# Two transformer layers: pooling and attention mixing, then squared-ReLU feed-forward

A Trainium2 kernel in raw Bass, and a series of changes to it. Each change is traced through the code, then its result is given.

The kernel runs two layers over 256 tokens of width 2048, and every large product is made from fp32 operands split into a high and a low float32r part, with three matmuls per k-tile. SP streams weights in half units of four pairs into the four slots of `raw`, ACT copies them to `w_hi`, and the vector engine subtracts to make `w_lo`; `raw_loaded`, `hi_made` and `lo_made` count these steps, and `w_used` counts the pairs that PE has finished with. In the middle feed-forward groups, down units 1 to 3 treat odd pairs differently: ACT writes the negated high part into `w_lo`, and an accumulating DMA issued from the GpSimd queue adds the weight, with `neg_made` ordering the two and `lo_landed` holding PE until the sum has landed. For those pairs the vector engine only waits for `neg_made` and raises `lo_made` with a small copy into `seen`, so that the pair count stays in step. The results of most weight units are taken out of two accumulator banks under `acc_done`, `w_used` and `acc_free`, and GpSimd also makes the reciprocal roots and applies the post-norm gains.

## The inputs

The reference program's inputs, by name, type and shape:

~~~text
x: float32 [1, 256, 2048]
positions: int32 [1, 256]
g_mix_pre: float32 [2, 2048]
w_in: float32 [2, 2048, 4096]
g_attn_out: float32 [2, 1024]
w_pool: float32 [2, 4, 256, 256]
pool_scale: float32 [2, 1024]
g_pool_out: float32 [2, 1024]
w_out: float32 [2, 2048, 2048]
g_mix_post: float32 [2, 2048]
g_ffn_pre: float32 [2, 2048]
w_up: float32 [2, 2048, 8192]
w_down: float32 [2, 8192, 2048]
g_ffn_post: float32 [2, 2048]
~~~

## The kernel

This version passes the check below. Parts that the changes do not touch are left out, as marked.

~~~python
import numpy as np
import concourse.bass as bass
from concourse import mybir
F32 = mybir.dt.float32
F32R = mybir.dt.float32r
I32 = mybir.dt.int32
ALU = mybir.AluOpType
ACT = mybir.ActivationFunctionType
AX = mybir.AxisListType
P = 128
D = 2048
SEQ = 256
DEPTH = 2
T = SEQ // P
HALF_W = D // 2
HEADS = HALF_W // 128
WINDOWS = (2, 4, 8, 16)
GROUP = HALF_W // len(WINDOWS)
D_FF = 4 * D
ROPE = 32
THETA = 500000.0
EPS = 1e-6
NEG_BIG = -1e30
CH = 512
KT = D // P
PAIRS = 4
FF_GROUPS = D_FF // D
UNITS_A = 8
CHUNKS = D // CH
HU_B1 = 2 * UNITS_A
HU_B2 = HU_B1 + CHUNKS
HU_F = HU_B2 + CHUNKS
HU_GROUP = 4 * CHUNKS
HU_LAYER = HU_F + FF_GROUPS * HU_GROUP
ACC_B1 = UNITS_A
ACC_B2 = ACC_B1 + CHUNKS
ACC_F = ACC_B2 + CHUNKS
ACC_LAYER = ACC_F + FF_GROUPS * 2 * CHUNKS
TB_Y = 4
TB_QK = 6
TB_H2 = 14
TB_F = 18
TB_LAYER = TB_F + FF_GROUPS * CHUNKS
XG_Y = 8
XG_O = 12
XG_H2 = 16
XG_LAYER = 24
SQ_Y = 8
SQ_B2 = 10
SQ_H2 = 18
SQ_F = 26
SQ_LAYER = 34
RS_X1, RS_P, RS_A, RS_POST1, RS_X2, RS_POST2 = 0, 2, 3, 4, 6, 8
RS_LAYER = 10
COL_X1, COL_P, COL_A, COL_POST1, COL_X2, COL_POST2 = 0, 2, 4, 6, 8, 10
G_MIX, G_FFN, G_ATTN, G_POOL, G_LAYER = 0, 16, 32, 40, 48
Y_ORDER = [(0, 0), (1, 0), (0, 1), (1, 1)]
def mix_order(t, c):
    return 4 * (c // 2) + 2 * t + c % 2
def ff_order(t, c):
    return 2 * c + t
BAND = P + max(WINDOWS) // 2
BAND_AT = SEQ - BAND
RING = 2 * PAIRS
RAW = PAIRS
XG_SLOTS = 2
T_INIT = 2 * CHUNKS
def trunc_bits(v, bits):
    m, e = np.frexp(v)
    return float(np.ldexp(np.trunc(np.ldexp(m, bits)), int(e) - bits))
def build(nc, x_in, positions, g_mix_pre, w_in, g_attn_out, w_pool, pool_scale, g_pool_out,
          w_out, g_mix_post, g_ffn_pre, w_up, w_down, g_ffn_post, out):
    top = [((nc.sbuf_base + 31) // 32) * 32]
    def region(nbytes):
        at = top[0]
        top[0] += (nbytes + 31) // 32 * 32
        assert top[0] <= nc.sbuf_usable_end, top[0]
        return at
    def at(name, shape, dtype, offset):
        return nc.alloc_sbuf_tensor_at(name, shape, dtype, offset=offset)
    def own(name, shape, dtype=F32):
        return at(name, shape, dtype, region(4 * int(np.prod(shape[1:]))))
# ... lines 83 to 125 left out
    pos_i = own("pos_i", [P, T], I32)
    ss_x = own("ss_x", [P, T, CHUNKS])
    ss_post = own("ss_post", [P, T, CHUNKS])
    ss_p = own("ss_p", [P, T])
    mean_sq = own("mean_sq", [P, 12])
    rstd = own("rstd", [P, 12])
    neg_max = own("neg_max", [P, HEADS, T])
    den = own("den", [P, HEADS, T])
    rden = own("rden", [P, HEADS, T])
    minus_half = own("minus_half", [P, 2])
    ones = own("ones", [P, 1])
    warm = own("warm", [P, 1])
    seen = own("seen", [P, 4])
    rt = [own(f"rt{n}", [P, T, ROPE // 2]) for n in range(6)]
    rt_i = own("rt_i", [P, T, ROPE // 2], I32)
    pos_f = own("pos_f", [P, T])
    freq = own("freq", [P, ROPE // 2])
    acc_bank = [nc.alloc_psum_tensor(f"acc_bank{t}", [P, CH], F32) for t in range(T)]
    t_bank = [nc.alloc_psum_tensor(f"t_bank{n}", [P, CH], F32) for n in range(2)]
    s_bank = [nc.alloc_psum_tensor(f"s_bank{n}", [P, CH], F32) for n in range(2)]
    o_bank = nc.alloc_psum_tensor("o_bank", [P, CH], F32)
    ssa_bank = nc.alloc_psum_tensor("ssa_bank", [P, CH], F32)
    sem = nc.alloc_semaphore
    gains_loaded, others_loaded, pos_loaded = (sem("gains_loaded"), sem("others_loaded"),
                                               sem("pos_loaded"))
# ... lines 151 to 155 left out
    stored = sem("stored")
    hi_made, lo_made, w_used = sem("hi_made"), sem("lo_made"), sem("w_used")
    acc_done = sem("acc_done")
    acc_free = [sem(f"acc_free{t}") for t in range(T)]
# ... lines 160 to 166 left out
    setup_done, gains_turned, gains_ready, gain_ready = (sem("setup_done"), sem("gains_turned"),
                                                         sem("gains_ready"), sem("gain_ready"))
    ident_made, table_step, band_ready, bias_ready = (sem("ident_made"), sem("table_step"),
                                                      sem("band_ready"), sem("bias_ready"))
    angle_ready, rope_table_ready = sem("angle_ready"), sem("rope_table_ready")
    pooled_done, pooled_ready, y_done, y_ready = (sem("pooled_done"), sem("pooled_ready"),
                                                  sem("y_done"), sem("y_ready"))
    rope_step = sem("rope_step")
    s_done, score_ready, max_ready = sem("s_done"), sem("score_ready"), sem("max_ready")
    exp_done, rden_ready, prob_ready = sem("exp_done"), sem("rden_ready"), sem("prob_ready")
    o_done, o_squared, o_summed = sem("o_done"), sem("o_squared"), sem("o_summed")
    ssa_done = sem("ssa_done")
    neg_made = sem("neg_made")
    lo_landed = [sem(f"lo_landed{n}") for n in range(4)]
    def h_cols(t):
        return slice(t * P, (t + 1) * P)
    def c_cols(c):
        return slice(c * CH, (c + 1) * CH)
    ld = bass.ds
    def f_out(dst, u, t):
        return dst[:, ld(u * 4, 4), h_cols(t)]
    def result_stands(eng, t, result, hu):
        if t == 0:
            eng.wait_ge(acc_done, result + 1)
        else:
            eng.wait_ge(w_used, RING + PAIRS * hu + PAIRS)
    def summed_unit(l, g, c):
        return (l * (FF_GROUPS - 2) + g - 1) * (CHUNKS - 1) + c - 1
    with nc.Block() as block:
        @block.sync
        def _(sp):
# ... lines 198 to 200 left out
            sp.dma_start(x[:, 0, 0:D // 2], x_rows[0][:, 0:D // 2]).then_inc(x_loaded[0], 16)
            def load_half(w, l, row, col, hu):
                for p in range(PAIRS):
                    sp.wait_ge(lo_made, hu * PAIRS + p + 1)
                    src = w[ld(l, 1), ld(row + p * 2 * P, 2 * P), ld(col, CH)]
                    sp.dma_start(raw[:, p, :].rearrange("p (k c) -> p k c", k=2),
                                 src.rearrange("a (k p) c -> p (a k) c", p=P)
                                 ).then_inc(raw_loaded[p], 16)
            def load_unit(w, l, row, col, hu):
                load_half(w, l, row, col, hu)
                load_half(w, l, row + HALF_W, col, hu + 1)
            def load_post_row(g, l):
                src = g[ld(l, 1), :].to_broadcast([P, D])
                sp.dma_start(post_row[:, :], src).then_inc(post_row_loaded, 16)
            def load_group(l, g):
                hu = l * HU_LAYER + HU_F + g * HU_GROUP
                with sp.Fori(0, CHUNKS) as u:
                    load_unit(w_up, l, 0, g * D + u * CH, hu + u * 2)
                with sp.Fori(0, CHUNKS) as c:
                    load_unit(w_down, l, g * D, c * CH, hu + 2 * CHUNKS + c * 2)
# ... lines 221 to 244 left out
            for t in range(T):
                for c in range(CHUNKS):
                    sp.wait_ge(x_ready, 16 * DEPTH + t * CHUNKS + c + 1)
                    sp.dma_start(out_rows[t][:, c_cols(c)], x[:, t, c_cols(c)]).then_inc(stored, 16)
            sp.wait_ge(stored, 16 * T * CHUNKS)
        @block.tensor
        def _(pe):
            def pair(t, p, hu, half, hi, lo, k0, bank, first, last, result):
                slot = half * PAIRS + p
                begin, end = first and p == 0, last and p == PAIRS - 1
                if begin:
                    pe.wait_ge(acc_free[t], result + 1)
                if t == 0:
                    pe.wait_ge(lo_made, hu * PAIRS + p + 1 + RAW)
                for k in range(2):
                    kt = k0 + 2 * p + k
                    xh, xl = hi[:, kt, h_cols(t)], lo[:, kt, h_cols(t)]
                    wh = w_hi[:, slot, c_cols(k)]
                    wl = w_lo[:, slot, c_cols(k)]
                    pe.matmul(bank[:, :], xh, wh, start=begin and k == 0, stop=False)
                    pe.matmul(bank[:, :], xh, wl, start=False, stop=False)
                    mm = pe.matmul(bank[:, :], xl, wh, start=False, stop=end and k == 1)
                if t == 1:
                    mm.then_inc(w_used, 1)
                elif end:
                    mm.then_inc(acc_done, 1)
            def lo_by_dma(l, g, c):
                def before(n, p):
                    if n < 2 and p % 2:
                        pe.wait_ge(lo_landed[2 * n + p // 2], 16 * summed_unit(l, g, c) + 16)
                return before
            def unit(hu, result, hi, lo, before=None):
                for n in range(4):
                    t, half = n // 2, n % 2
                    for p in range(PAIRS):
                        if before is not None:
                            before(n, p)
                        pair(t, p, hu + half, half, hi, lo, 8 * half, acc_bank[t],
                             half == 0, half == 1, result)
            def h_turns(l, h, which):
                for i in which:
                    t, c = i // CHUNKS, i % CHUNKS
                    pe.wait_ge(x_ready, l * 16 + 8 * h + i + 1)
                    if i >= 2:
                        pe.wait_ge(xg_ready, l * XG_LAYER + (0, XG_H2)[h] + i - 1)
                    for j in range(4):
                        tr = pe.transpose(t_bank[i % 2][:, h_cols(j)],
                                          x[:, t, c * CH + j * P:c * CH + (j + 1) * P],
                                          ident[:, :])
                    tr.then_inc(tb_done[i % 2], 1)
            def h_first_unit(l, h):
                def before(n, p):
                    if (n, p) == (1, 1):
                        h_turns(l, h, (4, 5))
                    if (n, p) == (2, 1):
                        h_turns(l, h, (6, 7))
                    if p % 2 == 0:
                        pe.wait_ge(st_lo, XG_SLOTS + l * XG_LAYER + (0, XG_H2)[h]
                                   + 2 * n + p // 2 + 1)
                return before
# ... lines 305 to 316 left out
            with pe.Fori(0, DEPTH) as l:
# ... lines 318 to 350 left out
                def y_turn(i):
                    t, c = Y_ORDER[i]
                    pe.wait_ge(y_ready, l * 4 + 2 * c + 2)
                    if i >= 2:
                        pe.wait_ge(xg_ready, l * XG_LAYER + XG_Y + i - 1)
                    for j in range(4):
                        tr = pe.transpose(t_bank[i % 2][:, h_cols(j)],
                                          y[:, c, t, h_cols(j)], ident[:, :])
                    tr.then_inc(tb_done[i % 2], 1)
# ... lines 360 to 386 left out
                def turn_probs(c):
                    for e in range(2):
                        pe.wait_ge(prob_ready, l * HEADS + 2 * c + e + 1)
                        pe.wait_ge(tb_free[e], l * 8 + 2 * c + 1)
                        for kt in range(T):
                            for t in range(T):
                                tr = pe.transpose(
                                    t_bank[e][:, kt * SEQ + t * P:kt * SEQ + (t + 1) * P],
                                    probs[:, e, t, h_cols(kt)], ident[:, :])
                        tr.then_inc(tb_done[e], 1)
# ... lines 397 to 479 left out
                def turn_f(g, u, t):
                    pe.wait_ge(f_ready, l * 32 + g * 8 + u * 2 + t + 1)
                    pe.wait_ge(flo_made, l * 32 + g * 8 + u * 2 + t + 1)
                    for j in range(4):
                        tr = pe.transpose(t_bank[t][:, h_cols(j)], act_f[:, t, h_cols(j)],
                                          ident[:, :])
                    tr.then_inc(tb_done[t], 1)
                def group(g, first, last):
                    hu = hu0 + HU_F + g * HU_GROUP
                    r = a0 + ACC_F + g * (2 * CHUNKS)
                    h_before = h_first_unit(l, 1) if first else None
                    def up_first(n, p):
                        if h_before is not None:
                            h_before(n, p)
                        if (n, p) == (3, 2):
                            turn_f(g, 0, 0)
                    unit(hu, r, h_hi, h_lo, up_first)
                    with pe.Fori(1, CHUNKS) as u:
                        def up_next(n, p):
                            if (n, p) == (1, 2):
                                turn_f(g, u - 1, 1)
                            if (n, p) == (3, 2):
                                turn_f(g, u, 0)
                        unit(hu + u * 2, r + u, h_hi, h_lo, up_next)
                    def down_first(n, p):
                        if (n, p) == (1, 2):
                            turn_f(g, CHUNKS - 1, 1)
                        if p == 0:
                            pe.wait_ge(flo_made, T + l * 32 + g * 8 + (3, 7, 4, 8)[n])
                    def down_last(n, p):
                        if (n, p) in ((2, 3), (3, 1)):
                            with pe.If(l < DEPTH - 1):
                                h_turns(l + 1, 0, (0, 1) if n == 2 else (2, 3))
                    unit(hu + 2 * CHUNKS, r + CHUNKS, f_hi, f_lo, down_first)
                    with pe.Fori(1, CHUNKS - 1 if last else CHUNKS) as c:
                        unit(hu + 2 * CHUNKS + c * 2, r + CHUNKS + c, f_hi, f_lo,
                             None if first or last else lo_by_dma(l, g, c))
                    if last:
                        unit(hu + HU_GROUP - 2, r + 2 * CHUNKS - 1, f_hi, f_lo, down_last)
                group(0, True, False)
                with pe.Fori(1, FF_GROUPS - 1) as g:
                    group(g, False, False)
                group(FF_GROUPS - 1, False, True)
        @block.scalar
        def _(act):
            def split_hi(hu, half, which=range(PAIRS)):
                for p in which:
                    act.wait_ge(raw_loaded[p], hu * 16 + 16)
                    act.wait_ge(w_used, hu * PAIRS + p + 1)
                    act.copy(w_hi[:, half * PAIRS + p, :], raw[:, p, :]).then_inc(hi_made, 1)
            def split_hi_neg(hu, half):
                for p in range(PAIRS):
                    split_hi(hu, half, (p,))
                    if p % 2:
                        act.mul(w_lo[:, half * PAIRS + p, :], raw[:, p, :], -1.0
                                ).then_inc(neg_made, 1)
            def stationary_hi(i, dst, slot, k):
                act.wait_ge(xg_ready, i + 1)
                act.copy(dst, xg[:, slot, :].rearrange("p (k n) -> p k n", k=k)).then_inc(st_hi, 1)
            def h_chunks(l, h, which):
                for i in which:
                    t, c = i // CHUNKS, i % CHUNKS
                    stationary_hi(l * XG_LAYER + (0, XG_H2)[h] + i,
                                  h_hi[:, 4 * c:4 * c + 4, h_cols(t)], i % 2, 4)
            def h_squares(l, h, t):
                for c in range(CHUNKS):
                    i = t * CHUNKS + c
                    act.wait_ge(x_ready, l * 16 + 8 * h + i + 1)
                    if h or i:
                        act.wait_ge(sq_done, l * SQ_LAYER + (0, SQ_H2)[h] + i)
                    act.activation(junk[:, :], x[:, t, c_cols(c)], ACT.Square,
                                   accum_out=ss_x[:, t, c:c + 1]).then_inc(sq_done, 1)
            def h_first_unit(l, h, hu):
                split_hi(hu + 1, 1, (1, 2, 3))
                h_squares(l, h, 0)
                h_chunks(l, h, range(4, 8))
                h_squares(l, h, 1)
            def take_proj(l, u, t):
                act.wait_ge(rstd_ready, T + l * RS_LAYER + RS_X1 + t + 1)
                result_stands(act, t, l * ACC_LAYER + u, l * HU_LAYER + u * 2 + 1)
                act.mul(proj_out(u, t), acc_bank[t][:, :], rstd[:, COL_X1 + t:COL_X1 + t + 1]
                        ).then_inc(acc_free[t], 1)
            def proj_out(u, t):
                if isinstance(u, int):
                    return proj[:, u, t, :]
                return proj[:, ld(u, 1), t, :].rearrange("p a c -> p (a c)")
            act.wait_ge(ones_made, 1)
            act.copy(warm[:, :], ones[:, :]).then_inc(warm_done, 1)
            x_rows = x_in[0].rearrange("(t p) d -> t p d", p=P)
            act.wait_ge(x_loaded[0], 16)
# ... lines 570 to 585 left out
            with act.Fori(0, DEPTH) as l:
# ... lines 587 to 605 left out
                def take_pooled(g):
                    act.wait_ge(pooled_done, l * 4 + g + 1)
                    act.copy(pooled_t[:, 2 * g:2 * g + 2, :],
                             s_bank[g % 2][:, :].rearrange("p (c n) -> p c n", c=2)
                             ).then_inc(pooled_ready, 1)
# ... lines 611 to 625 left out
                def take_qk(c):
                    for e in range(2):
                        act.wait_ge(tb_done[e], l * TB_LAYER + TB_QK + 2 * c + 1)
                        act.copy(qk_t[:, e, :], t_bank[e][:, :]).then_inc(tb_free[e], 1)
                def exponentials(c):
                    for e in range(2):
                        h = 2 * c + e
                        act.wait_ge(max_ready, l * HEADS + h + 1)
                        for t in range(T):
                            ex = act.activation(probs[:, e, t, :], probs[:, e, t, :], ACT.Exp,
                                                bias=neg_max[:, h, t:t + 1],
                                                accum_out=den[:, h, t:t + 1])
                            ex.then_inc(exp_done, 1)
# ... lines 639 to 644 left out
                def take_probs_t(c):
                    for e in range(2):
                        act.wait_ge(tb_done[e], l * TB_LAYER + TB_QK + 2 * c + 2)
                        act.copy(probs_t[:, e, :, :],
                                 t_bank[e][:, :].rearrange("p (k n) -> p k n", k=2)
                                 ).then_inc(tb_free[e], 1)
                def take_mix(t, c):
                    act.wait_ge(rstd_ready, T + l * RS_LAYER + RS_P + 1)
                    result_stands(act, t, a0 + ACC_B1 + c, hu0 + HU_B1 + c)
                    act.mul(acc[:, t, c_cols(c)], acc_bank[t][:, :],
                            rstd[:, COL_P + t:COL_P + t + 1]).then_inc(acc_free[t], 1)
# ... lines 656 to 674 left out
                def post_square(base, n, result, t, c):
                    act.wait_ge(acc_free[t], 1 + result + 1)
                    act.wait_ge(sq_done, l * SQ_LAYER + base + n)
                    act.activation(junk[:, :], acc[:, t, ld(c * CH, CH)], ACT.Square,
                                   accum_out=ss_post[:, t, ld(c, 1)]).then_inc(sq_done, 1)
                def mix_square(t, c):
                    post_square(SQ_B2, mix_order(t, c), a0 + ACC_B2 + c, t, c)
# ... lines 682 to 696 left out
                def activate(g, u, t):
                    act.wait_ge(rstd_ready, T + l * RS_LAYER + RS_X2 + t + 1)
                    result_stands(act, t, a0 + ACC_F + g * 8 + u,
                                  hu0 + HU_F + g * HU_GROUP + u * 2 + 1)
                    act.activation(act_f[:, t, :], acc_bank[t][:, :], ACT.Relu,
                                   scale=rstd[:, COL_X2 + t:COL_X2 + t + 1]
                                   ).then_inc(acc_free[t], 1)
                    act.wait_ge(acc_free[t], 1 + a0 + ACC_F + g * 8 + u + 1)
                    act.activation(act_f[:, t, :], act_f[:, t, :], ACT.Square
                                   ).then_inc(f_ready, 1)
                def f_chunk_hi(g, u, t):
                    act.wait_ge(tb_done[t], l * TB_LAYER + TB_F + g * 4 + u + 1)
                    act.copy(f_out(f_hi, u, t), t_bank[t][:, :].rearrange("p (k n) -> p k n", k=4)
                             ).then_inc(fhi_made, 1)
                def up_unit(g, u, hu):
                    activate(g, u, 0)
                    split_hi(hu + 2, 0)
                    f_chunk_hi(g, u, 0)
                    split_hi(hu + 3, 1, (0, 1, 2))
                    activate(g, u, 1)
                    split_hi(hu + 3, 1, (3,))
                    f_chunk_hi(g, u, 1)
                def group(g, first, last):
                    hu = hu0 + HU_F + g * HU_GROUP
                    if first:
                        h_first_unit(l, 1, hu)
                    with act.Fori(0, CHUNKS) as u:
                        up_unit(g, u, hu + u * 2)
                    if not last:
                        split = split_hi if first else split_hi_neg
                        with act.Fori(0, CHUNKS - 1) as c:
                            split(hu + 8 + c * 2 + 2, 0)
                            split(hu + 8 + c * 2 + 3, 1)
                        split_hi(hu + HU_GROUP, 0)
                        split_hi(hu + HU_GROUP + 1, 1)
                        return
                    r = a0 + ACC_F + g * 8 + CHUNKS
                    with act.Fori(0, CHUNKS - 1) as c:
                        post_square(SQ_F, c * 2, r + c, 0, c)
                        split_hi(hu + 8 + c * 2 + 2, 0)
                        split_hi(hu + 8 + c * 2 + 3, 1)
                        post_square(SQ_F, c * 2 + 1, r + c, 1, c)
                    c = CHUNKS - 1
                    post_square(SQ_F, 2 * c, r + c, 0, c)
                    with act.If(l < DEPTH - 1):
                        split_hi(hu + HU_GROUP, 0)
                        h_chunks(l + 1, 0, (0, 1))
                        h_chunks(l + 1, 0, (2, 3))
                        split_hi(hu + HU_GROUP + 1, 1, (0,))
                    post_square(SQ_F, 2 * c + 1, r + c, 1, c)
                    act.wait_ge(sq_done, (l + 1) * SQ_LAYER)
                group(0, True, False)
                with act.Fori(1, FF_GROUPS - 1) as g:
                    group(g, False, False)
                group(FF_GROUPS - 1, False, True)
        @block.vector
        def _(dve):
            def split_lo(hu, half, which=range(PAIRS)):
                for p in which:
                    dve.wait_ge(hi_made, hu * PAIRS + p + 1)
                    slot = half * PAIRS + p
                    dve.tensor_tensor(w_lo[:, slot, :], raw[:, p, :],
                                      w_hi[:, slot, :].bitcast(F32), ALU.subtract
                                      ).then_inc(lo_made, 1)
            def split_lo_even(l, g, c, hu, half):
                for p in range(PAIRS):
                    if p % 2 == 0:
                        split_lo(hu, half, (p,))
                    else:
                        dve.wait_ge(neg_made, 4 * summed_unit(l, g, c) + 2 * half + p // 2 + 1)
                        dve.tensor_copy(seen[:, 2 * half + p // 2:2 * half + p // 2 + 1], ones[:, :]).then_inc(lo_made, 1)
            def scaled(i, slot, bank, g, k):
                dve.wait_ge(st_lo, i + 1)
                dve.tensor_tensor(
                    xg[:, slot, :].rearrange("p (k n) -> p k n", k=k),
                    bank[:, :].rearrange("p (k n) -> p k n", k=k),
                    gain[:, g:g + k, None].to_broadcast([P, k, CH // k]), ALU.mult
                    ).then_inc(xg_ready, 1)
            def mean(col, src):
                dve.tensor_scalar(src, src, 1.0 / D, EPS, ALU.mult, ALU.add,
                                  accum_out=mean_sq[:, col:col + 1]).then_inc(mean_ready, 1)
            def add_posts(l, h, which):
                for i in which:
                    t, c = i // CHUNKS, i % CHUNKS
                    col = (COL_POST2, COL_POST1)[h] + t
                    dve.wait_ge(rstd_ready, l * RS_LAYER + h * (RS_POST1 + T) + t + 1)
                    dve.wait_ge(post_ready, l * 4 * CHUNKS + h * (2 * CHUNKS)
                                + (ff_order, mix_order)[h](t, c) + 1)
                    dve.scalar_tensor_tensor(x[:, t, c_cols(c)], acc[:, t, c_cols(c)],
                                             rstd[:, col:col + 1], x[:, t, c_cols(c)],
                                             ALU.mult, ALU.add).then_inc(x_ready, 1)
            def h_chunks(l, h, which):
                for i in which:
                    dve.wait_ge(tb_done[i % 2], l * TB_LAYER + (0, TB_H2)[h] + i // 2 + 1)
                    scaled(l * XG_LAYER + (0, XG_H2)[h] + i, i % 2, t_bank[i % 2],
                           (G_MIX, G_FFN)[h] + 4 * (i % CHUNKS), 4)
            def mean_x(l, h, t):
                dve.wait_ge(sq_done, l * SQ_LAYER + (0, SQ_H2)[h] + 4 + 4 * t)
                mean((COL_X1, COL_X2)[h] + t, ss_x[:, t, :])
            def h_first_unit(l, h, hu):
                add_posts(l, h, (4, 5))
                split_lo(hu + 1, 1, (2, 3))
                mean_x(l, h, 0)
                h_chunks(l, h, (4, 5))
                add_posts(l, h, (6, 7))
                h_chunks(l, h, (6, 7))
            dve.sem_inc(lo_made, RAW)
            dve.sem_inc(flo_made, T)
            dve.memset(ones[:, :], 1.0).then_inc(ones_made, 1)
            dve.memset(rstd[:, :], 1.0).then_inc(setup_done, 1)
            dve.memset(acc[:, 1, :], 0.0).then_inc(setup_done, 1)
# ... lines 808 to 831 left out
            for n in range(2):
                src = s_bank[1][:, (2 + n) * KT:(3 + n) * KT]
                dve.tensor_copy(gains_half[:, n, 0:DEPTH, :],
                                src.rearrange("p (l k) -> p l k", l=DEPTH)).then_inc(gains_ready, 1)
            split_lo(1, 1, (0, 1))
            dve.wait_ge(gain_ready, 4)
# ... lines 838 to 840 left out
            with dve.Fori(0, DEPTH) as l:
# ... lines 842 to 871 left out
                def scale_pooled(g):
                    dve.wait_ge(y_done, l * 4 + g + 1)
                    row = scale_row[:, g * GROUP:(g + 1) * GROUP]
                    dve.tensor_tensor(y[:, g // 2, :, (g % 2) * GROUP:(g % 2 + 1) * GROUP],
                                      s_bank[g % 2][:, :].rearrange("p (t n) -> p t n", t=T),
                                      row[:, None, :].to_broadcast([P, T, GROUP]), ALU.mult
                                      ).then_inc(y_ready, 1)
# ... lines 879 to 893 left out
                dve.tensor_scalar(mean_sq[:, COL_P:COL_P + 2], ss_p[:, :], 1.0 / HALF_W, EPS,
                                  ALU.mult, ALU.add).then_inc(mean_ready, 1)
                def masked_scores(c):
                    for e in range(2):
# ... lines 898 to 901 left out
                        dve.scalar_tensor_tensor(
                            probs[:, e].rearrange("p t n -> p (t n)"), s_bank[e][:, :],
                            float(P) ** -0.5, bias[:, :, :].rearrange("p t n -> p (t n)"),
                            ALU.mult, ALU.add).then_inc(score_ready, 1)
                        dve.wait_ge(score_ready, l * HEADS + h + 1)
                        dve.tensor_reduce(neg_max[:, h, :], probs[:, e, :, :], AX.X, ALU.max,
                                          negate=True).then_inc(max_ready, 1)
                def normalised(c):
                    for e in range(2):
# ... lines 911 to 916 left out
                        dve.tensor_scalar(probs[:, e, 1, :], probs[:, e, 1, :], rden[:, h, 1:2],
                                          None, ALU.mult).then_inc(prob_ready, 1)
                split_lo(hu0 + 16, 0)
                dve.wait_ge(bias_ready, 1)
# ... lines 921 to 940 left out
                def mixed(t, c):
                    result_stands(dve, t, a0 + ACC_B2 + c, hu0 + HU_B2 + c)
                    dve.scalar_tensor_tensor(acc[:, t, c_cols(c)],
                                             (acc_bank, s_bank)[c % 2][t][:, :],
                                             rstd[:, COL_A + t:COL_A + t + 1],
                                             acc[:, t, c_cols(c)], ALU.mult, ALU.add
                                             ).then_inc(acc_free[t], 1)
                def mean_post(base, n, col, t):
                    dve.wait_ge(sq_done, l * SQ_LAYER + base + n + 1)
                    mean(col + t, ss_post[:, t, :])
                dve.wait_ge(ssa_done, l + 1)
                dve.tensor_scalar(mean_sq[:, COL_A:COL_A + 2], ssa_bank[:, 0:2],
                                  1.0 / HALF_W, EPS, ALU.mult, ALU.add).then_inc(mean_ready, 1)
                dve.wait_ge(rstd_ready, T + l * RS_LAYER + RS_A + 1)
                mixed(0, 0)
# ... lines 956 to 974 left out
                def f_chunk_lo(g, u, t):
                    dve.wait_ge(fhi_made, l * 32 + g * 8 + u * 2 + t + 1)
                    dve.tensor_tensor(f_out(f_lo, u, t),
                                      t_bank[t][:, :].rearrange("p (k n) -> p k n", k=4),
                                      f_out(f_hi, u, t).bitcast(F32), ALU.subtract
                                      ).then_inc(flo_made, 1)
                def down_sum(g, c, t, first):
                    result_stands(dve, t, a0 + ACC_F + g * 8 + CHUNKS + c,
                                  hu0 + HU_F + g * HU_GROUP + 2 * CHUNKS + c * 2 + 1)
                    dst = acc[:, t, ld(c * CH, CH)]
                    if first:
                        dve.tensor_copy(dst, acc_bank[t][:, :]).then_inc(acc_free[t], 1)
                    else:
                        dve.tensor_tensor(dst, acc_bank[t][:, :], dst, ALU.add
                                          ).then_inc(acc_free[t], 1)
                def group(g, first, last):
                    hu = hu0 + HU_F + g * HU_GROUP
                    def up_unit(u, at_start):
                        split_lo(hu + u * 2 + 2, 0)
                        if at_start:
                            mean_x(l, 1, 1)
                        f_chunk_lo(g, u, 0)
                        split_lo(hu + u * 2 + 3, 1)
                        f_chunk_lo(g, u, 1)
                    if first:
                        h_first_unit(l, 1, hu)
                        up_unit(0, True)
                    with dve.Fori(1 if first else 0, CHUNKS) as u:
                        up_unit(u, False)
                    with dve.Fori(0, CHUNKS - 1) as c:
                        down_sum(g, c, 0, first)
                        if first or last:
                            split_lo(hu + 8 + c * 2 + 2, 0)
                            split_lo(hu + 8 + c * 2 + 3, 1)
                        else:
                            split_lo_even(l, g, c + 1, hu + 8 + c * 2 + 2, 0)
                            split_lo_even(l, g, c + 1, hu + 8 + c * 2 + 3, 1)
                        down_sum(g, c, 1, first)
                    if not last:
                        down_sum(g, CHUNKS - 1, 0, first)
                        split_lo(hu + HU_GROUP, 0)
                        split_lo(hu + HU_GROUP + 1, 1)
                        down_sum(g, CHUNKS - 1, 1, first)
                        return
                    c = CHUNKS - 1
                    for src, at_col in ((gains_d, G_MIX), (gains_half, G_ATTN)):
                        n = 2 * src.shape[3]
                        dve.tensor_copy(gain[:, at_col:at_col + n],
                                        src[:, :, ld(l + 1, 1), :].rearrange("p y a k -> p (y a) k")
                                        ).then_inc(gain_ready, 1)
                    down_sum(g, c, 0, first)
                    mean_post(SQ_F, ff_order(0, c), COL_POST2, 0)
                    add_posts(l + 1, 0, range(4))
                    with dve.If(l < DEPTH - 1):
                        dve.wait_ge(gain_ready, 4 + 2 * l + 2)
                        h_chunks(l + 1, 0, (0, 1))
                        split_lo(hu + HU_GROUP, 0, (0, 1, 2))
                        h_chunks(l + 1, 0, (2, 3))
                        split_lo(hu + HU_GROUP, 0, (3,))
                    down_sum(g, c, 1, first)
                    with dve.If(l < DEPTH - 1):
                        split_lo(hu + HU_GROUP + 1, 1, (0,))
                    mean_post(SQ_F, ff_order(1, c), COL_POST2, 1)
                    with dve.If(l < DEPTH - 1):
                        split_lo(hu + HU_GROUP + 1, 1, (1,))
                group(0, True, False)
                with dve.Fori(1, FF_GROUPS - 1) as g:
                    group(g, False, False)
                group(FF_GROUPS - 1, False, True)
            add_posts(DEPTH, 0, range(4, 8))
        @block.gpsimd
        def _(pool):
            def stationary_lo(i, hi, lo, slot, k):
                pool.wait_ge(st_hi, i + 1)
                pool.tensor_tensor(lo, xg[:, slot, :].rearrange("p (k n) -> p k n", k=k),
                                   hi.bitcast(F32), ALU.subtract).then_inc(st_lo, 1)
            def h_chunks(l, h, which):
                for i in which:
                    t, c = i // CHUNKS, i % CHUNKS
                    stationary_lo(l * XG_LAYER + (0, XG_H2)[h] + i,
                                  h_hi[:, 4 * c:4 * c + 4, h_cols(t)],
                                  h_lo[:, 4 * c:4 * c + 4, h_cols(t)], i % 2, 4)
            def h_first_unit(l, h):
                root(l, (RS_X1, RS_X2)[h], (COL_X1, COL_X2)[h])
                h_chunks(l, h, range(4, 8))
                root(l, (RS_X1, RS_X2)[h] + 1, (COL_X1, COL_X2)[h] + 1)
            def root(l, rs, col, n=1):
                pool.wait_ge(mean_ready, l * RS_LAYER + rs + 1)
                pool.tensor_tensor(rstd[:, col:col + n], mean_sq[:, col:col + n],
                                   minus_half[:, 0:n], ALU.pow).then_inc(rstd_ready, 1)
            def add_low_parts(l):
                for g in range(1, FF_GROUPS - 1):
                    for c in range(1, CHUNKS):
                        for half in range(2):
                            for p in (1, 3):
                                k = 2 * half + p // 2
                                row = g * D + half * HALF_W + p * 2 * P
                                pool.wait_ge(neg_made, 4 * summed_unit(l, g, c) + k + 1)
                                src = w_down[l, row:row + 2 * P, c_cols(c)]
                                pool.dma_start(
                                    w_lo[:, half * PAIRS + p, :].rearrange("p (k c) -> p k c", k=2),
                                    src.rearrange("(k p) c -> p k c", p=P),
                                    accum_op=ALU.add).then_inc(lo_landed[k], 16)
            def post_gain(l, h, t, c):
                pool.wait_ge(sq_done, l * SQ_LAYER + (SQ_F, SQ_B2)[h]
                             + (ff_order, mix_order)[h](t, c) + 1)
                part = acc[:, t, c_cols(c)]
                pool.tensor_tensor(part, part, post_row[:, c_cols(c)], ALU.mult
                                   ).then_inc(post_ready, 1)
            pool.sem_inc(st_lo, XG_SLOTS)
            pool.sem_inc(rstd_ready, T)
            pool.sem_inc(post_ready, T_INIT)
            pool.memset(ident[:, :], 0.0).then_inc(ident_made, 1)
            pool.memset(minus_half[:, :], -0.5).then_inc(table_step, 1)
            pool.wait_ge(ident_made, 1)
# ... lines 1090 to 1093 left out
            def step(ins):
                steps[0] += 1
                ins.then_inc(table_step, 1)
                pool.wait_ge(table_step, steps[0])
            def rope_tables():
                ang, theta_c, r, turns, p1, p2 = (a[:, :, :] for a in rt)
                q = rt_i[:, :, :]
                half = ROPE // 2
                inv = THETA ** (-np.arange(0, ROPE, 2, dtype=np.float64) / ROPE)
                inv = inv.astype(np.float32)
# ... lines 1104 to 1193 left out
            with pool.Fori(0, DEPTH) as l:
                xg0 = l * XG_LAYER
                h_first_unit(l, 0)
                with pool.If(l < 1):
                    rope_tables()
                    bias_table()
                    band_table()
                for i in range(4):
                    t, c = Y_ORDER[i]
                    stationary_lo(xg0 + XG_Y + i, f_hi[:, 8 + 4 * c:12 + 4 * c, h_cols(t)],
                                  f_lo[:, 8 + 4 * c:12 + 4 * c, h_cols(t)], i % 2, 4)
                root(l, RS_P, COL_P, 2)
                for c in range(CHUNKS):
                    stationary_lo(xg0 + XG_O + c, f_hi[:, 2 * c:2 * c + 2, :],
                                  f_lo[:, 2 * c:2 * c + 2, :], c % 2, 2)
                root(l, RS_A, COL_A, 2)
                pool.wait_ge(post_row_loaded, l * 32 + 16)
                for t, c in ((0, 0), (0, 1), (1, 0), (1, 1), (0, 2)):
                    post_gain(l, 1, t, c)
                root(l, RS_POST1, COL_POST1)
                post_gain(l, 1, 0, 3)
                h_chunks(l, 1, range(4))
                post_gain(l, 1, 1, 2)
                root(l, RS_POST1 + 1, COL_POST1 + 1)
                post_gain(l, 1, 1, 3)
                h_first_unit(l, 1)
                with pool.If(l < 1):
                    add_low_parts(0)
                with pool.If(l > 0):
                    add_low_parts(1)
                pool.wait_ge(post_row_loaded, l * 32 + 32)
                for c in range(CHUNKS - 1):
                    for t in range(T):
                        post_gain(l, 0, t, c)
                root(l, RS_POST2, COL_POST2)
                post_gain(l, 0, 0, CHUNKS - 1)
                with pool.If(l < DEPTH - 1):
                    h_chunks(l + 1, 0, range(4))
                root(l, RS_POST2 + 1, COL_POST2 + 1)
                post_gain(l, 0, 1, CHUNKS - 1)
_INS = ("x", "positions", "g_mix_pre", "w_in", "g_attn_out", "w_pool", "pool_scale", "g_pool_out",
        "w_out", "g_mix_post", "g_ffn_pre", "w_up", "w_down", "g_ffn_post")
def kernel(**inputs):
    import concourse.bacc as bacc
    from concourse.bass_utils import run_bass_kernel_spmd
    nc = bacc.Bacc("TRN2", target_bir_lowering=False, num_devices=1, dynamic_dma_scratch_size=1024)
    arrays, args = {}, []
    for name in _INS:
        a = np.ascontiguousarray(inputs[name])
        arrays[f"in_{name}"] = a
        args.append(nc.dram_tensor(f"in_{name}", a.shape, mybir.dt.from_np(a.dtype),
                                   kind="ExternalInput").ap())
    out = nc.dram_tensor("out", (1, SEQ, D), F32, kind="ExternalOutput").ap()
# ... lines 1247 to 1250 left out
~~~

## The check

Each version is built for the chip and then run in the instruction-level simulator with its race detector on. The run must end, and the outputs must be finite and agree with the reference within bounds. A version can fail by a data race (a PSUM bank conflict among them), a semaphore race, a deadlock, NaN or inf, wrong values, a read of memory that it has not written, or a refusal by the build. The simulator fills memory that was never written with NaN and refuses most reads of bytes that still belong to an earlier tile.

## Change 1, to the kernel above

~~~diff
--- before.py
+++ after.py
@@ -764,7 +764,7 @@
                         split_lo(hu, half, (p,))
                     else:
                         dve.wait_ge(neg_made, 4 * summed_unit(l, g, c) + 2 * half + p // 2 + 1)
-                        dve.tensor_copy(seen[:, 2 * half + p // 2:2 * half + p // 2 + 1], ones[:, :]).then_inc(lo_made, 1)
+                        dve.sem_inc(lo_made, 1)
             def scaled(i, slot, bank, g, k):
                 dve.wait_ge(st_lo, i + 1)
                 dve.tensor_tensor(
~~~

The change replaces the `tensor_copy` into `seen` that `split_lo_even` issues for odd `p` with a bare `dve.sem_inc(lo_made, 1)` after the same wait on `neg_made`. Two things are to be checked: whether `raw` of an odd pair is reloaded only after `split_hi_neg` has read it, and whether each count of `lo_made` is reached only after the subtract of the preceding even pair has completed.

The first half unit with bare increments is 24 + 16 + 8 + 2 = 50, in layer 0, group 1. SP reloads `raw[:, 1, :]` for half unit 51 at `lo_made` >= 51 * 4 + 2 = 206. The odd pair's increment stands behind the wait for `neg_made` >= 1, which `act.mul` raises on completing its read of that slot, and pair 2's subtract is issued later still. Count 206 therefore follows the read, and the first place holds.

`dve.sem_inc(lo_made, RAW)` gives 4 and each pair adds one, so 204 stands before half unit 50 and pair 0's subtract is to make 205. SP waits for 51 * 4 + 1 = 205 before overwriting `raw[:, 0, :]`, which that subtract reads.

The bare increment is a sequencer operation, and the Trainium skill's PSUM page says the sequencer waits only for earlier instructions to be dispatched. The `neg_made` wait follows ACT, whose pair 1 needs `raw_loaded[1]`, loaded behind count 202, and `w_used` from half unit 48. Neither follows pair 0's subtract, so either update can make 205: a semaphore race.

Verdict: it fails with a semaphore race.

Result: the version failed with a semaphore race.

~~~text
SemaphoreRace: DVE (I-7651) increments semaphore 117:lo_made from 205 to 206 and is not ordered after SP (I-8789)'s wait for it >= 205, which can be met by DVE (I-7633) (incremented it to 205) and also by this update: on hardware the wait may pass after either.
~~~

## Change 2, to the kernel above

~~~diff
--- before.py
+++ after.py
@@ -764,7 +764,7 @@
                         split_lo(hu, half, (p,))
                     else:
                         dve.wait_ge(neg_made, 4 * summed_unit(l, g, c) + 2 * half + p // 2 + 1)
-                        dve.tensor_copy(seen[:, 2 * half + p // 2:2 * half + p // 2 + 1], ones[:, :]).then_inc(lo_made, 1)
+                        dve.sem_inc(lo_made, 1)
             def scaled(i, slot, bank, g, k):
                 dve.wait_ge(st_lo, i + 1)
                 dve.tensor_tensor(
@@ -1062,19 +1062,6 @@
                 pool.wait_ge(mean_ready, l * RS_LAYER + rs + 1)
                 pool.tensor_tensor(rstd[:, col:col + n], mean_sq[:, col:col + n],
                                    minus_half[:, 0:n], ALU.pow).then_inc(rstd_ready, 1)
-            def add_low_parts(l):
-                for g in range(1, FF_GROUPS - 1):
-                    for c in range(1, CHUNKS):
-                        for half in range(2):
-                            for p in (1, 3):
-                                k = 2 * half + p // 2
-                                row = g * D + half * HALF_W + p * 2 * P
-                                pool.wait_ge(neg_made, 4 * summed_unit(l, g, c) + k + 1)
-                                src = w_down[l, row:row + 2 * P, c_cols(c)]
-                                pool.dma_start(
-                                    w_lo[:, half * PAIRS + p, :].rearrange("p (k c) -> p k c", k=2),
-                                    src.rearrange("(k p) c -> p k c", p=P),
-                                    accum_op=ALU.add).then_inc(lo_landed[k], 16)
             def post_gain(l, h, t, c):
                 pool.wait_ge(sq_done, l * SQ_LAYER + (SQ_F, SQ_B2)[h]
                              + (ff_order, mix_order)[h](t, c) + 1)
@@ -1217,10 +1204,18 @@
                 root(l, RS_POST1 + 1, COL_POST1 + 1)
                 post_gain(l, 1, 1, 3)
                 h_first_unit(l, 1)
-                with pool.If(l < 1):
-                    add_low_parts(0)
-                with pool.If(l > 0):
-                    add_low_parts(1)
+                with pool.Fori(1, FF_GROUPS - 1) as g:
+                    with pool.Fori(1, CHUNKS) as c:
+                        for half in range(2):
+                            for p in (1, 3):
+                                k = 2 * half + p // 2
+                                pool.wait_ge(neg_made, 4 * summed_unit(l, g, c) + k + 1)
+                                src = w_down[ld(l, 1), ld(g * D + half * HALF_W + p * 2 * P, 2 * P),
+                                             ld(c * CH, CH)]
+                                pool.dma_start(
+                                    w_lo[:, half * PAIRS + p, :].rearrange("p (k c) -> p k c", k=2),
+                                    src.rearrange("a (k p) c -> p (a k) c", p=P),
+                                    accum_op=ALU.add).then_inc(lo_landed[k], 16)
                 pool.wait_ge(post_row_loaded, l * 32 + 32)
                 for c in range(CHUNKS - 1):
                     for t in range(T):
~~~

The change increments `lo_made` for odd pairs with `dve.sem_inc` and issues the accumulating DMAs from two `pool.Fori` loops with register-held offsets in place of `add_low_parts`. Two things are to be checked: whether each count of `lo_made` is reached only after the preceding even pair's subtract has completed, and whether each DMA's `neg_made` wait and `w_down` source match its `w_lo` slot.

In layer 0, group 1, `c` = 1 the half units are 50 and 51. With `RAW` = 4 counted in and one increment per pair, `lo_made` is 204 before half unit 50; pair 0's subtract is to make 205 and the bare `dve.sem_inc` of pair 1 is to make 206. SP's `sp.wait_ge(lo_made, hu * PAIRS + p + 1)` for half unit 51, pair 0, asks for 205 and then overwrites `raw[:, 0, :]`, which the subtract reads.

The subtract's increment fires on its completion. The bare one runs on the sequencer, which by the Trainium skill's PSUM page waits only for dispatch of what precedes it. Its `neg_made` wait follows ACT's `act.mul` of pair 1, which waits for no result of pair 0's subtract. Either update can thus lift 204 to 205 and release SP: a semaphore race.

In the loops, `k` runs 0 to 3 as `split_hi_neg` issues its four `act.mul`, so `4 * summed_unit(l, g, c) + k + 1` names the writer of slot `half * PAIRS + p`. The rows and columns equal those `load_half` fetched for that slot, so the second place holds.

Verdict: it fails with a semaphore race.

Result: the version failed with a semaphore race.

~~~text
SemaphoreRace: DVE (I-7651) increments semaphore 117:lo_made from 205 to 206 and is not ordered after SP (I-8775)'s wait for it >= 205, which can be met by DVE (I-7633) (incremented it to 205) and also by this update: on hardware the wait may pass after either.
~~~

## Change 3, to the kernel above

~~~diff
--- before.py
+++ after.py
@@ -135,7 +135,7 @@
     minus_half = own("minus_half", [P, 2])
     ones = own("ones", [P, 1])
     warm = own("warm", [P, 1])
-    seen = own("seen", [P, 4])
+    seen = own("seen", [P, 1])
     rt = [own(f"rt{n}", [P, T, ROPE // 2]) for n in range(6)]
     rt_i = own("rt_i", [P, T, ROPE // 2], I32)
     pos_f = own("pos_f", [P, T])
@@ -764,7 +764,7 @@
                         split_lo(hu, half, (p,))
                     else:
                         dve.wait_ge(neg_made, 4 * summed_unit(l, g, c) + 2 * half + p // 2 + 1)
-                        dve.tensor_copy(seen[:, 2 * half + p // 2:2 * half + p // 2 + 1], ones[:, :]).then_inc(lo_made, 1)
+                        dve.tensor_copy(seen[:, :], ones[:, :]).then_inc(lo_made, 1)
             def scaled(i, slot, bank, g, k):
                 dve.wait_ge(st_lo, i + 1)
                 dve.tensor_tensor(
~~~

The change shrinks `seen` to one column, and every `tensor_copy` in `split_lo_even` now writes that same column. Two things are to be checked: whether successive writes of `seen` on the vector engine are ordered as the race detector requires, and whether each increment of `lo_made` by that copy comes only after the preceding even pair's subtract has completed.

`seen` is now `[P, 1]`, and in half unit 50 (layer 0, group 1) the vector engine issues subtract 0, copy 1, subtract 2, copy 3, both copies writing the same column. Copy 3 waits for `neg_made` >= 2, raised by ACT's `act.mul` of pair 3. ACT needed `raw_loaded[3]` for half unit 50, which SP loaded after `lo_made` >= 50 * 4 + 4 = 204, the last subtract of half unit 49. Its `w_used` wait reaches back to half unit 48. Copy 1 makes count 206, so no wait ahead of copy 3 covers it.

The Trainium skill's VectorE page says the flush between vector ops is no data-visibility fence, so issue order does not order the two writes: a data race on `seen`. Only the detector's rule is broken; both copies write 1.0 from `ones`, and a chip would come to no harm.

At the second place, the copy is an engine instruction behind the subtract in the strict FIFO queue of one pipeline, and its attached increment fires on its completion. Count 206 follows 205, and this place holds.

Verdict: it fails with a data race.

Result: the version failed with a data race.

~~~text
RaceCondition: Single-core race (core 0)
WRITE(seen_100) without proper synchronization with prior op WRITE(seen_100) which is DVE instruction #352, but this WRITE is only synchronized with DVE instructions through #348.
Prior Instruction I-7651 : DVE TensorCopy wait:S[neg_made]>=R[DVE_tmp_7648] out=[dt.float32@seen_100_set:[[1, 128], [1, 1]]] in=[dt.float32@ones_98_set:[[1, 128], [1, 1]]]  update:S[lo_made]++1
Current Instruction I-7659 : DVE TensorCopy wait:S[neg_made]>=R[DVE_tmp_7656] out=[dt.float32@seen_100_set:[[1, 128], [1, 1]]] in=[dt.float32@ones_98_set:[[1, 128], [1, 1]]]  update:S[lo_made]++1
~~~

## Change 4, to the kernel above

~~~diff
--- before.py
+++ after.py
@@ -1001,20 +1001,12 @@
                         up_unit(0, True)
                     with dve.Fori(1 if first else 0, CHUNKS) as u:
                         up_unit(u, False)
-                    with dve.Fori(0, CHUNKS - 1) as c:
+                    with dve.Fori(0, CHUNKS - 1 if last else CHUNKS) as c:
                         down_sum(g, c, 0, first)
-                        if first or last:
-                            split_lo(hu + 8 + c * 2 + 2, 0)
-                            split_lo(hu + 8 + c * 2 + 3, 1)
-                        else:
-                            split_lo_even(l, g, c + 1, hu + 8 + c * 2 + 2, 0)
-                            split_lo_even(l, g, c + 1, hu + 8 + c * 2 + 3, 1)
+                        split_lo(hu + 8 + c * 2 + 2, 0)
+                        split_lo(hu + 8 + c * 2 + 3, 1)
                         down_sum(g, c, 1, first)
                     if not last:
-                        down_sum(g, CHUNKS - 1, 0, first)
-                        split_lo(hu + HU_GROUP, 0)
-                        split_lo(hu + HU_GROUP + 1, 1)
-                        down_sum(g, CHUNKS - 1, 1, first)
                         return
                     c = CHUNKS - 1
                     for src, at_col in ((gains_d, G_MIX), (gains_half, G_ATTN)):
~~~

The change makes the vector engine call `split_lo` for all pairs in every group's down units and, in every group but the last, folds the last unit into the loop. Two things are to be checked: whether the writes of an odd `w_lo` slot by `split_lo`, `split_hi_neg` and `add_low_parts` are ordered and leave the low part, and whether `raw` is reloaded only after `split_hi_neg` has read it.

For half unit 50 (layer 0, group 1, down unit 1), pair 1, ACT still runs `split_hi_neg`: the copy to `w_hi` raises `hi_made` to 50 * 4 + 2 = 202, then `act.mul` writes the negated value into `w_lo` slot 1 and raises `neg_made`. The vector engine now runs `split_lo` on that pair, waits only for `hi_made` >= 202, and writes the same slot 1. The copy that meets this wait precedes `act.mul`, and no wait on `neg_made` remains on the vector engine.

The two writes are thus unordered: a data race on `w_lo`. Pool's DMA, released by `neg_made`, also adds the weight to slot 1, unordered against the subtract. If the subtract falls between `act.mul` and the DMA, the slot holds low part plus weight. This clash lies behind the first, since the DMA cannot start until `act.mul` completes.

For `raw`, SP reloads `raw[:, 1, :]` at `lo_made` >= 206, which the subtract raises without waiting for `act.mul` to read that slot. This second fault comes later, because the reload needs the completion of a subtract whose write already conflicts.

Verdict: it fails with a data race.

Result: the version failed with a data race.

~~~text
RaceCondition: Single-core race (core 0)
WRITE(w_lo_52) without proper synchronization with prior op WRITE(w_lo_52) which is Activation instruction #374, but this WRITE is only synchronized with Activation instructions through #373.
Prior Instruction I-5974 : ACT Activation out=[dt.float32r@w_lo_52_set+1024:[[8192, 128], [1, 1024]]] in=[dt.float32@raw_50_set+1024:[[4096, 128], [1, 1024]], 0, -1, 0] func=ActivationFunctionType.Identity  update:S[neg_made]++1
Current Instruction I-7585 : DVE TensorTensor wait:S[hi_made]>=R[DVE_tmp_7582] out=[dt.float32r@w_lo_52_set+1024:[[8192, 128], [1, 1024]]] in=[dt.float32@raw_50_set+1024:[[4096, 128], [1, 1024]], dt.float32@w_hi_51_set+1024:[[8192, 128], [1, 1024]]] op=AluOpType.subtract  update:S[lo_made]++1
~~~
